# A change to a kernel

A Trainium2 kernel in Tile. Each change is traced through the code before it is run; then its result is given, and at the end why.

## The inputs

From the reference program:

~~~python
D_MODEL = 2048
BATCH = 1
SEQ = 256
DEPTH = 1
DEC_BATCH = 8
DEC_SEQ = 1
PAST_LEN = 2048
PAGE_SIZE = 128
HEAD_DIM = 64
ATT_WIDTH = D_MODEL // 2
N_Q_HEADS = ATT_WIDTH // HEAD_DIM
N_KV_HEADS = 4
GQA_GROUP = N_Q_HEADS // N_KV_HEADS
KV_WIDTH = N_KV_HEADS * HEAD_DIM
RWKV_WIDTH = D_MODEL - ATT_WIDTH
RWKV_HEADS = RWKV_WIDTH // HEAD_DIM
WINDOW = 128
BLOCK = 128
N_BUCKETS = 32
MAX_DISTANCE = 128
DECAY_LORA = 64
AAA_LORA = 64
GATE_LORA = 128
D_FF = 5504
ATT_COLS = ATT_WIDTH + 2 * KV_WIDTH
SHIFT_COLS = 3 * RWKV_WIDTH + DECAY_LORA + AAA_LORA + GATE_LORA
IN_COLS = ATT_COLS + SHIFT_COLS
RMS_EPS = 1e-5
GN_EPS = 64e-5
FFN_RES = 0.5
kernel_name = "hymba_swa_sink_rwkv7_macaron_step"
~~~

The reference program's inputs, by name, type and shape:

~~~text
x_prompt: float32 [1, 256, 2048]
x_sample: float32 [8, 1, 2048]
cache_k: float32 [1, 8, 128, 4, 64]
cache_v: float32 [1, 8, 128, 4, 64]
state_wkv: float32 [1, 8, 16, 64, 64]
state_shift: float32 [1, 8, 3328]
rel_bias: float32 [32, 16]
ffn1_norm: float32 [1, 2048]
ffn1_w_gate: float32 [1, 2048, 5504]
ffn1_w_up: float32 [1, 2048, 5504]
ffn1_w_down: float32 [1, 5504, 2048]
mix_norm: float32 [1, 2048]
w_in: float32 [1, 2048, 4864]
attn_sinks: float32 [1, 16]
shift_mu: float32 [1, 3328]
decay_w0: float32 [1, 1024]
decay_w2: float32 [1, 64, 1024]
aaa_a0: float32 [1, 1024]
aaa_a2: float32 [1, 64, 1024]
gate_g2: float32 [1, 128, 1024]
key_k: float32 [1, 1024]
key_a: float32 [1, 1024]
bonus_r_k: float32 [1, 16, 64]
ln_x_w: float32 [1, 1024]
ln_x_b: float32 [1, 1024]
w_out: float32 [1, 2048, 2048]
ffn2_norm: float32 [1, 2048]
ffn2_w_gate: float32 [1, 2048, 5504]
ffn2_w_up: float32 [1, 2048, 5504]
ffn2_w_down: float32 [1, 5504, 2048]
final_norm: float32 [2048]
~~~

## The kernel

This version passes the check below. Parts that the changes do not touch are left out, as marked.

~~~python
import math
from contextlib import ExitStack, nullcontext
import numpy as np
import concourse.bass as bass
import concourse.tile as tile
from concourse import mybir
F32 = mybir.dt.float32
F32R = mybir.dt.float32r
AF = mybir.ActivationFunctionType
ALU = mybir.AluOpType
AX = mybir.AxisListType
P = 128
NP = 256
NB = 8
T = NP + NB
D = 2048
KD = 16
FF = 5504
NF = 43
NPAIR = 8
NSH = 26
NIN = 38
HALF = (slice(0, 64), slice(64, 128))
PARTS = [8, 7, 7, 7, 7, 7]
BATCH = [2, 2, 2, 2]
CH, NRAW, NHL = 4, 6, 4
NACC, NM = 3, 5
NH, NQ, NT, NLD = 16, 8, 16, 8
ROW = 320
NWARM = 11
NGM, NKR, NUV, NTT, NBT = 10, 5, 3, 2, 5
LAG = (8, 8, 5, 8)
P1 = (1, 3, 1, 1)
P2 = (2, 4, 1, 1)
TURN = 4
HOP = 3
NSTEP = 3
DWAIT = (11, 13, 13, 7)
PW = (2, 1, 3, 3, 9)
PZ = (2, 4, 2, 4)
PX = (1, 2, 1, 1)
DL = 2
XA = 3
ROWS = ((0, 96), (96, 96), (192, 72))
ALPHA = math.exp(-0.5)
LKV = 26
SEQ = [('b', 0), ('b', 1), ('b', 2), ('kv', 0), ('kv', 1), ('kv', 2), ('kv', 3), ('q', 0), ('q', 1), ('q', 2), ('q', 3), ('b', 3), ('q', 4), ('q', 5), ('q', 6), ('q', 7)]
PASS = [[0, 1, 2, 3], [8, 9, 10, 11, 12, 13, 14, 15], [4, 5, 6, 7]]
VG1, VGM, VG2, VGF = 0, 16, 32, 48
VMU, VKK, VKA, VA0, VW0, VRK, VLW, VLB, VSK, VSD = 64, 90, 98, 106, 114, 122, 130, 138, 146, 162
NVEC = 163
CID, CBO, CCM, CMK = 0, 128, 256, 384
def body(tc, I, O):
    nc = tc.nc
    V, A, G, TE, SP = nc.vector, nc.scalar, nc.gpsimd, nc.tensor, nc.sync
    cnt = [0]
    big = [None]
    def uid(s):
        cnt[0] += 1
        return f"{s}{cnt[0]}"
    def tt(e, out, a, b, op):
        return e.tensor_tensor(out=out, in0=a, in1=b, op=op)
    def stt(out, a, s, b, op0, op1):
        return V.scalar_tensor_tensor(out=out, in0=a, scalar=s, in1=b, op0=op0, op1=op1)
    def ts(e, out, a, s1, op0, s2=None, op1=None):
        k = {} if op1 is None else dict(op1=op1)
        e.tensor_scalar(out=out, in0=a, scalar1=s1, scalar2=s2, op0=op0, **k)
    def act(out, in_, f, **k):
        return A.activation(out=out, in_=in_, func=f, **k)
    def bc(ap, shape):
        return ap.broadcast_to(list(shape))
    def mm(out, lhsT, rhs, start=True, stop=True, **k):
        return TE.matmul(out, lhsT, rhs, start=start, stop=stop, **k)
    def behind(i):
        tc.add_manual_dep(i.ins, big[0].ins.name, mybir.DependencyInfo(mybir.DependencyClass.NoSync, mybir.DependencyReason.SCHED_ONLY))
        return i
    tasks = []
    def tick(hold=()):
        for g in list(tasks):
            if g not in hold and next(g, tasks) is tasks:
                tasks.remove(g)
    def drain(only, hold=()):
        while any(g in only for g in tasks):
            tick(hold)
    def spawn(g):
        tasks.append(g)
        return g
    def pause(n):
        for _ in range(n):
            yield
    with ExitStack() as ctx:
        cp = ctx.enter_context(tc.tile_pool(name="cp", bufs=1))
        sp = ctx.enter_context(tc.tile_pool(name="sp", bufs=1))
        wp = ctx.enter_context(tc.tile_pool(name="wp", bufs=1))
        pp = ctx.enter_context(tc.tile_pool(name="pp", bufs=1, space=bass.MemoryType.PSUM))
        dp = ctx.enter_context(tc.tile_pool(name="dp", bufs=1, space=bass.MemoryType.DRAM))
        cur = [None]
        def blk(tag, n, dt=F32):
            t = sp.tile([P, n * ROW + (16 if tag == "e" else 0)], dt, tag=tag, bufs=1, name=uid(tag))
            return [t[:, j * ROW:j * ROW + T] for j in range(n)]
        def pairs(*rows):
            return [(t[j], t[j - 1]) for t in rows for j in range(len(t) - 1, 0, -2)]
        def tmp(shape=(P, T), dt=F32):
            pool, n = cur[0]
            return pool.tile(list(shape), dt, tag="t", bufs=n, name=uid("t"))
        def acc():
            return pp.tile([P, 512], F32, tag="acc", bufs=NACC, name=uid("acc"))
        def mp():
            return pp.tile([P, 512], F32, tag="m", bufs=NM, name=uid("m"))
        def chunk(src, n, e, ahead=True):
            w = n * P
            with tc.high_priority() if ahead else nullcontext():
                raw = wp.tile([P, CH * P], F32, tag="raw", bufs=NRAW, name=uid("raw"))
                hi = wp.tile([P, CH * P], F32R, tag="hi", bufs=NHL, name=uid("hi"))
                lo = wp.tile([P, CH * P], F32R, tag="lo", bufs=NHL, name=uid("lo"))
                SP.dma_start(raw[:, :w], src)
                A.copy(hi[:, :w], raw[:, :w])
                tt(e, lo[:, :w], raw[:, :w], hi[:, :w].bitcast(F32), ALU.subtract)
            return hi, lo
        def gemm(ps, src, xs, step=None, rng=None, ahead=True, ready=None):
            n = len(xs)
            for k0 in range(0, n, CH):
                k1 = min(n, k0 + CH)
                if rng and k0 not in rng:
                    continue
                hi, lo = ready or chunk(src[:, k0 * P:k1 * P], k1 - k0, V, ahead)
                for k in range(k0, k1):
                    xh, xl = xs[k]
                    c = slice((k - k0) * P, (k - k0 + 1) * P)
                    mm(ps[:, :T], hi[:, c], xh, k == 0, False)
                    mm(ps[:, :T], hi[:, c], xl, False, False)
                    big[0] = mm(ps[:, :T], lo[:, c], xh, False, k == n - 1)
                if step:
                    step()
        vec = cp.tile([P, NVEC], F32, name="vec")
        C = cp.tile([P, 512], F32, name="C")
        ss = cp.tile([P, NSH, NB], F32, name="ss")
        ones = cp.tile([P, P], F32, name="ones")
        G.memset(ones, 1.0)
        eps = cp.tile([P, 2], F32, name="eps")
        G.memset(eps[:, 0:1], 1e-5)
# ... lines 142 to 146 left out
        def vc(i):
            return vec[:, i:i + 1]
        class Norm:
            def __init__(self, col, to=None, sq=None, most=2, gains=None):
                self.gains = vec[:, col:col + KD] if gains is None else gains
                self.most, self.xs, self.sums = most, [], [[], []]
                self.to, self.sq, self.free = to, sq, []
            def split(self, x, pin=False):
                k = len(self.xs)
                g = self.gains[:, k:k + 1]
                hi, lo = self.to[k]
                keep = tc.keep_in_program_order if pin else lambda i: i
                ins = keep(act(hi, x, AF.Copy, scale=g))
                keep(stt(lo, x, g, hi.bitcast(F32), ALU.mult, ALU.subtract))
                self.xs.append((hi, lo))
                return ins
            def square(self, x, e=0, pin=False):
                if not (self.sums[0] or self.sums[1] or self.free):
                    self.free = list(self.sq)
                sq = self.free.pop(0)
                keep = tc.keep_in_program_order if pin else lambda i: i
                if e:
                    keep(tt(V, sq, x, x, ALU.mult))
                else:
                    keep(act(sq, x, AF.Square))
                self.sums[e].append(sq)
                if len(self.sums[e]) == self.most:
                    a, b, *c = self.sums[e]
                    keep(tt((G, V)[e], b, b, a, ALU.add))
                    self.sums[e] = [b, *c]
                    self.free.append(a)
            def rstd(self, r):
                ps = mp()
                p = self.sums[0] + self.sums[1]
                for i, q in enumerate(p):
                    mm(ps[:, :T], ones, q, i == 0, i == len(p) - 1)
                act(r, ps[:, :T], AF.Sqrt, scale=1.0 / D, bias=eps[:, 0:1])
                V.reciprocal(r, r)
                return r
        def early(pi):
            keep = tc.keep_in_program_order
            if pi == 1:
                keep(A.dma_start(vec, I["vec"]))
                keep(A.dma_start(C, I["cst"]))
                keep(A.dma_start(ss, I["shs"]))
        copies = [(n, c, b) for n, c in (("ks", "ck"), ("vs", "cv")) for b in range(NB)]
        def copy_one():
            n, c, b = copies.pop()
            tc.keep_in_program_order(A.dma_start(O[n][b, 0:127, :], I[c][b, 1:128, :]))
        lows = list(range(6))
        def low_one():
            q = lows.pop(0)
            for e, x in enumerate(chunk(I["low"][:, q * 512:(q + 1) * 512], CH, V)):
                A.dma_start(low[:, 2 * q:2 * q + 2, e], x.bitcast(F32).rearrange("p (k c) -> p k c", k=2))
        def hblock(nf):
            h = cur[0][0].tile([P, max(PARTS), 2, ROW], F32R, tag="h", bufs=2, name=uid("h"))
            return [(h[:, k, 1, :T], h[:, k, 0, :T]) for k in reversed(range(nf))]
        def ffn(nrm, xr, gu, dn, nxt, load, begin=None, side=None, ready=None, end=None):
            rstd = None
            f0 = 0
            for pi, nf in enumerate(PARTS):
                hs = hblock(nf)
                late = []
                if begin:
                    early(pi)
                first = pi == 0
                if first:
                    banks = [acc() for _ in range(NACC)] + [mp() for _ in range(NM)]
                    n0 = len(banks) // 2
                    for k in range(len(nrm.xs), CH):
                        at = load(k)
                    for k0 in range(0, KD, CH):
                        if begin and k0 + CH < KD:
                            begin(k0 // CH + 1)
                        xs = nrm.xs + [None] * (KD - len(nrm.xs))
                        for i, ps in enumerate(banks):
                            with tc.issue_after(at.ins) if begin and k0 == 0 < i else nullcontext():
                                gemm(ps, gu[i // 2, i % 2], xs, rng=(k0,), ahead=False, ready=ready)
                            ready = None
                            if i >= len(banks) - CH and k0 + CH < KD:
                                load(k0 + CH + i - len(banks) + CH)
                    for f in range(n0):
                        raw = [tmp(), tmp()]
                        V.tensor_copy(raw[0], banks[2 * f][:, :T])
                        A.copy(raw[1], banks[2 * f + 1][:, :T])
                        late.append((f, *raw))
                for f in range(f0 + n0 if first else f0, f0 + nf):
                    pgu = [acc(), acc()]
                    if first and f == n0:
                        sq = iter(range(KD))
                        def step():
                            for k in [x for _, x in zip(range(2), sq)]:
                                nrm.square(xr[k], k % 2, True)
                    else:
                        step = None
                    if begin and pi and copies:
                        copy_one()
                    if begin and pi > 2 and lows:
                        low_one()
                    if side and pi:
                        next(side, None)
                    for ps, w in zip(pgu, (gu[f, 0], gu[f, 1])):
                        gemm(ps, w, nrm.xs, step)
                    last = f == f0 + nf - 1
                    if rstd is None:
                        rstd = nrm.rstd(tmp())
                    late.append((f, *(x[:, :T] for x in pgu)))
                    now = [late.pop()]
                    for _ in range(len(late) if last else min(len(late), 2 if first and f == n0 + 1 else 1)):
                        now.append(late.pop(0))
                    for j, pg, pu in now:
                        E = V if last else G
                        g = tmp()
                        tt(V, g, pg, rstd, ALU.mult)
# ... lines 261 to 264 left out
                        tt(E, u, u, s, ALU.mult)
                        hi, lo = hs[j - f0]
                        A.copy(hi, u)
                        tt(E, lo, u, hi.bitcast(F32), ALU.subtract)
                if pi == len(PARTS) - 1:
                    nrm.xs = None
                for o in range(KD):
                    ps = acc()
                    gemm(ps, dn[o, :, f0 * P:(f0 + nf) * P], hs)
                    if end and pi == len(PARTS) - 1 and o == KD - 1:
                        end(ps, xr[o])
                        continue
                    stt(xr[o], ps[:, :T], 0.5, xr[o], ALU.mult, ALU.add)
                    if pi == len(PARTS) - 1:
                        nxt(o)
                f0 += nf
        def first_ffn(n2):
            def load(k0):
                return n1.split(xr[k0], True)
            def nxt(o):
                n2.split(xr[o])
                n2.square(xr[o])
                A.dma_start(xsp[o], xr[o])
            with tc.tile_pool(name="f1", bufs=1) as fp:
                cur[0] = (fp, NH)
                x0 = fp.tile([P, KD + T], F32, name="x0")
                A.dma_start(x0, I["x0"])
                n1 = Norm(VG1, pairs(*xs4), ob, gains=x0[:, 0:KD])
                xr = [x0[:, KD:]]
                at = load(0)
                with tc.issue_after(at.ins):
                    first = chunk(I["gu1"][0, 0][:, 0:CH * P], CH, V, False)
                for e, j0, j1 in ((A, 1, 2), (SP, 2, 4)):
                    xg = fp.tile([P, j1 - j0, T], F32, name=uid("x"))
                    e.dma_start(xg, I["xT"][:, j0:j1, :])
                    xr += [xg[:, j] for j in range(j1 - j0)]
                def more(q):
                    xg = fp.tile([P, 4, T], F32, tag="x", bufs=3, name=uid("x"))
                    tc.keep_in_program_order(A.dma_start(xg, I["xT"][:, q * 4:q * 4 + 4, :]))
                    xr.extend(xg[:, j] for j in range(4))
                ffn(n1, xr, I["gu1"], I["dn1"], nxt, load, more, None, first)
        def dec_state(fp, XR):
            n = 4
            keep = tc.keep_in_program_order
            shp = (P, n, 64)
            def bj(i):
                return bc(XR[:, i:i + 1, :], shp)
            for k in range(64 // n):
                r = slice(k * n, k * n + n)
                S, t1, t2 = (fp.tile(list(shp), F32, tag="sd", bufs=9, name=uid("sd")) for _ in range(3))
                SP.dma_start(S, I["st"][:, r, :])
                yield
                keep(tt(V, t1, bc(XR[:, 3, r].unsqueeze(2), shp), bj(4), ALU.mult))
                keep(tt(V, S, S, bj(1), ALU.mult))
                keep(tt(V, t2, bc(XR[:, 0, r].unsqueeze(2), shp), bj(2), ALU.mult))
                keep(tt(V, S, S, t2, ALU.subtract))
                keep(tt(V, S, S, t1, ALU.add))
                yield
                SP.dma_start(O["wkvs"][:, r, :], S)
        def mixing(n2, n3, XD, XR):
            with tc.tile_pool(name="mx", bufs=1) as mx:
                cur[0] = (mx, NT)
                return mixing_body(mx, n2, n3, XD, XR)
        def mixing_body(mx, n2, n3, XD, XR):
            def fix(shape, name):
                return mx.tile(list(shape), F32, name=name)
            def ring(shape, tag, bufs):
                return mx.tile(list(shape), F32, tag=tag, bufs=bufs, name=uid(tag))
            def load(src, shape):
                t = ring(shape, "ld", NLD)
                SP.dma_start(t, src)
                return t
            ident, bo, cm = C[:, CID:CID + P], C[:, CBO:CBO + P], C[:, CCM:CCM + P]
# ... lines 338 to 344 left out
            PJ = [fix((P, 268), f"pj{i}") for i in range(3)]
# ... lines 346 to 348 left out
            unit = fix((P, 32), "unit")
            for i in range(4):
                G.tensor_copy(unit[i * 32:i * 32 + 32, :], ident[i * 32:i * 32 + 32, i * 32:i * 32 + 32])
            half = vec[:, VKA:VKA + 24]
            ts(V, half, half, 0.5, ALU.mult)
            less = fix((P, 8), "less")
            ts(V, less, half[:, 0:8], -1.0, ALU.mult, 1.0, ALU.add)
            mu = vec[:, VMU:VMU + NSH]
            ts(V, nmu, mu, -1.0, ALU.mult, 1.0, ALU.add)
            tt(V, ss, ss, bc(mu.unsqueeze(2), (P, NSH, NB)), ALU.mult)
            qd = fix((P, 2, NB, 4), "qd")
            nbat = len(BATCH)
            scr = [dp.tile([BATCH[b] * 16, 1024], F32, tag=f"sa{b}", name=f"sa{b}") for b in range(nbat)]
            mixed = [None] * 16
            have = [False]
            def win(t):
                ps = acc()
                gemm(ps, I["win"][t], n2.xs, tick)
                if not have[0]:
                    n2.rstd(rs)
                    have[0] = True
                return ps
            def shifted(t, d):
                ps = win(t)
                pj = PJ[t % 3]
                with tc.high_priority():
                    tt(V, pj[:, 1:1 + T], ps[:, :T], rs, ALU.mult)
                G.tensor_copy(shc[:, t, :], pj[:, NP:NP + NB + 1])
                act(d[:, :NP], pj[:, 0:NP], AF.Copy, scale=vc(VMU + t))
                A.copy(d[:, NP:], ss[:, t, :])
                stt(d, pj[:, 1:1 + T], nmu[:, t:t + 1], d, ALU.mult, ALU.add)
                return d
            lor = blk("e", 2, F32R)
            gate = [mx.tile([P, T], F32R, name=f"gate{i}") for i in range(2)]
            def parts(src):
                return [load(src[:, e], (P, 256)).bitcast(F32R) for e in range(2)]
            class Batch:
                pass
            def c4(x):
                return x[:, :NP].rearrange("p (c t) -> p c t", c=4)
            def prep(p, bt, k, xrr, xk, xv):
                lw = parts(low[:, p])
                zp, ap = mp(), mp()
                for j, ps in enumerate((zp, ap)):
                    for i, w in enumerate(lw):
                        mm(ps[:, :T], w[:, j * P:(j + 1) * P], lor[j], i == 0, i == 1)
                sg, a = tmp(), tmp()
# ... lines 396 to 421 left out
                BK, KR = ring((P, 4, 3, 64), "bk", 2), ring((P, 3, 4, 64), "kr", NKR)
# ... lines 423 to 428 left out
                ts(G, XD[:, 6, p, :], kk[:, NP:T], 0.5, ALU.mult)
                for i, src in ((2, b), (3, xv), (4, kx), (5, xrr)):
                    G.tensor_copy(XD[:, i, p, :], src[:, NP:T])
                dq = rk[:, T:].rearrange("p (s b) -> p s b", s=2)
                tt(G, XD[:, 7, p, :], XD[:, 1, p, :], XD[:, 5, p, :], ALU.mult)
# ... lines 434 to 437 left out
                for e in range(2):
                    for h in range(2):
                        A.copy(bt.UV[HALF[1 - h], e:4:2, k, HALF[h]],
                               vp[HALF[e], :256].rearrange("p (c t) -> p c t", c=2)[:, :, HALF[h]])
                yield from pause(PW[2])
# ... lines 443 to 446 left out
                tt(V, bv, bps[:, :T], xv, ALU.mult)
                A.copy(rk[:, T:], bps[:, T:T + 2 * NB])
                bt.near += 1
                yield from pause(PX[0])
                while bt.near < bt.n:
                    yield
                gps = [mp(), mp()]
# ... lines 454 to 457 left out
                for h in range(2):
                    gm = ring((P, 4, P), "gm", NGM)
                    bt.Gm[k][h] = gm
                    tt(V, gm, gps[h].rearrange("p (c t) -> p c t", c=4), bc(msk.unsqueeze(1), (P, 4, P)), ALU.mult)
                    for blk in range(2):
                        x = blk * 32
                        SP.dma_start(
                            scr[bt.i].rearrange("(h b k c) (s t) -> h b k s c t", h=2, b=2, c=4, s=32)[h, blk, k],
                            gm[h * 64 + x:h * 64 + x + 32, :, x:x + 32])
                    if h:
                        st = [load(I["sT"][p, :, 4 * i:4 * i + 4], (P, 4, 64)) for i in range(2)]
                    yield
                kp = mp()
                for tb in range(2):
                    TE.transpose(kp[:, tb * P:(tb + 1) * P], KR[:, 0, 2 * tb:2 * tb + 2, :], ident)
                for e in range(2):
                    for h in range(2):
                        A.copy(KR[HALF[h], 0, e:4:2, :],
                               kp[HALF[e], :256].rearrange("p (c t) -> p c t", c=2)[:, :, HALF[h]])
                bp = mp()
# ... lines 478 to 480 left out
                BT = ring((P, 4, P), "BT", NBT)
                A.copy(BT[:, :, HALF[0]], bp[:, :, HALF[0]])
                for h in range(2):
                    A.copy(BT[HALF[h], :, HALF[1]], bp[HALF[1 - h], :, HALF[1]])
                bt.BT[k] = BT
                yield from pause(PX[1])
                gv, dps = mp(), mp()
                for i in range(NB):
                    c, g = i // 2, i % 2
                    for h in range(2):
                        r, o = HALF[h], HALF[1 - h]
                        mm(dps[r, 2 * i:2 * i + 2], st[i // 4][r, i % 4, :], XD[r, 6:8, p, i])
                        if h == g:
                            mm(gv[r, c * 64:c * 64 + 64], bt.Gm[k][h][o, c, 0:64], bt.UV[o, c, k, r])
                A.copy(KR[:, 2], gv[:, :256].rearrange("p (c t) -> p c t", c=4))
                dv = dps[:, 0:16].rearrange("p (b s) -> p s b", s=2)
                A.copy(XD[:, 0, p, :], dv[:, 0])
# ... lines 498 to 502 left out
            def newbatch(i):
                bt = Batch()
                n = BATCH[i]
                bt.i, bt.n, bt.left, bt.p0, bt.near = i, n, n, sum(BATCH[:i]), 0
                bt.KR, bt.bv = [None] * n, [None] * n
                bt.Gm = [[None, None] for _ in range(n)]
                bt.BT = [None] * n
                bt.UV = ring((P, 4, n, P), "uv", NUV)
                return bt
            def chain(bt):
# ... lines 513 to 518 left out
                X = ring((ng * nr, 32, 32), "X", 1)
                Y = ring((ng * nr, nj, 32), "Xt", 1)
# ... lines 521 to 524 left out
                TT = ring((P, n * 4, 64), "TT", NTT)
# ... lines 526 to 537 left out
                YT = X[:, 0:nj, :]
                V.transpose(YT, Y)
                W, PT = ring((P, n, 3, 64), "W", 1), ring((P, n, 3, 64), "PT", 1)
                TN = PT.rearrange("p k c t -> p (k c t)")[:, :n * 128].rearrange("p (m t) -> p m t", t=32)
# ... lines 542 to 570 left out
                N = ring((P, n, 4, 64), "N", 1)
# ... lines 572 to 617 left out
                S = N[:, :, 0, :]
                for c in range(1, 4):
# ... lines 620 to 629 left out
                    S = Sn
# ... lines 631 to 638 left out
            def turned():
                yield from pause(TURN)
                ps, xt = mp(), mp()
                for i in range(5):
                    TE.transpose((ps, xt)[i > 3][0:64, i % 4 * P:i % 4 * P + P], XD[:, i, :, :], ident)
                yield
                for h in range(2):
                    A.copy(XR[HALF[h], 0:4], ps[0:64].rearrange("p (c t) -> p c t", c=4)[:, :, HALF[h]])
                    A.copy(XR[HALF[h], 4], xt[0:64, HALF[h]])
                yield
# ... lines 649 to 693 left out
            kvn = [None] * 2
            def kvtask(w, p, xs):
                for h in range(2):
                    r = HALF[h]
                    A.dma_start(O[("kp", "vp")[w]][p, r], xs[h % len(xs)][r, P:NP])
                    G.tensor_copy(dkv[r, w, p, :], xs[h % len(xs)][r, NP:T])
                yield
                x = xs[0]
                tp = mp()
                TE.transpose(tp[0:8, 256:384], dkv[:, w, p, :], ident)
                if w:
                    for tb in range(2):
                        TE.transpose(tp[:, tb * P:(tb + 1) * P], x[:, tb * P:(tb + 1) * P], ident)
                    Vt[p] = kvb[4 + p][:, :256].rearrange("p (c t) -> p c t", c=2)
                    A.copy(Vt[p], tp[:, :256].rearrange("p (c t) -> p c t", c=2))
                if p == 0:
                    kvn[w] = tmp((8, 256))
                A.copy(kvn[w][:, p * P:(p + 1) * P], tp[0:8, 256:384])
                if p:
                    A.dma_start(O[("ks", "vs")[w]][:, 127, :], kvn[w])
# ... lines 714 to 728 left out
            def attend(t, q):
                p = t // 4
                G.tensor_copy(qd[:, p, :, t % 4], q[:, NP:T])
                bs = [load(I["bias"][(2 * p + h) * 4 + t % 4], (P, 256)) for h in range(2)]
                yield
                spp = [mp(), mp()]
# ... lines 735 to 741 left out
                mxv = ring((P, 4), "mxv", 6)
                for h, sps in enumerate(spp):
                    s1, s0 = sc[h]
                    head = (2 * p + h) * 4 + t % 4
# ... lines 746 to 751 left out
                for s1, s0 in sc:
# ... lines 753 to 755 left out
                    TE.transpose(tp[:, 2 * P:3 * P], s1[:, P:256], ident)
                    A.copy(s1, tp[:, 0:256])
                    V.tensor_copy(s0, tp[:, 256:384])
                yield
# ... lines 760 to 762 left out
                for i, a in ((0, 0), (1, P)):
                    for h in (1, 0):
                        r = HALF[h]
                        hold(mm(op[r, a:NP], Vt[p][:, i, r], pt[h][i], i == 0, i == 1))
                        hold = tc.keep_in_program_order
                A.copy(q[:, :NP], op[:, :NP])
                mixed[8 + t] = q
            sd = fix((P, P), "sd")
            odv = [None]
            qbs = [fix((P, NB, 2, 4), f"qb{p}") for p in range(2)]
            def dec_scores(p):
# ... lines 774 to 779 left out
                for b in range(0, NB, 4):
                    kcs = [load(I["kc"][p, b // 2 + i], (P, 2, P)) for i in range(2)]
                    yield from pause(DL)
                    if b == 0:
                        sps = mp()
                        sv = sps[:, :64].rearrange("p (h x) -> p h x", h=2)
                    for j in range(4):
                        x = (b + j) * 4
                        for r in HALF:
                            mm(sv[r, :, x:x + 4], kcs[j // 2][:, j % 2, r], qb[:, b + j])
                A.copy(sd.rearrange("p (h x) -> p h x", h=2)[:, :, p * 32:p * 32 + 32], sv)
            def dec_attend(att, scores):
                while any(g in tasks for g in scores):
                    yield
                st = sd
# ... lines 795 to 800 left out
                for h in range(2):
                    r = HALF[h]
                    mm(s2[r, P:P + 1], pr[r], ones[r, 0:1])
                bd = load(I["bd"], (P, 129))
                s = tmp((P, 129))
                mxv = ring((P, 4), "mxv", 6)
# ... lines 807 to 814 left out
                pt = sd
                A.copy(pt, tp[:, 0:P])
                pn = mp()
                mm(pn[:, 0:P], ones, dg)
# ... lines 819 to 827 left out
                ov, pv = (x[:, :P].rearrange("p (h x) -> p h x", h=2) for x in (op, pt))
                cvs = [load(I["cv"][b], (P, 256)) for b in range(2)]
                yield
                for b in range(NB):
                    for p in range(2):
                        c0 = p * 32 + b * 4
                        for h in range(2):
                            mm(ov[HALF[h], h, c0:c0 + 4], cvs[0][:, p * P:(p + 1) * P][:, HALF[h]], pv[:, h, c0:c0 + 4])
                    cvs.pop(0)
                    if b + 2 < NB:
                        cvs.append(load(I["cv"][b + 2], (P, 256)))
                    if b % 2:
                        yield
                of = od.rearrange("p a b i -> p (a b i)")
                for h in range(2):
                    r = HALF[h]
                    tt(V, of[r], ov[r, h, :], of[r], ALU.add)
                odv[0] = od
            la = shifted(0, tmp())
            act(la[0:64, :], la[0:64, :], AF.Tanh)
            for r, x in zip(HALF, lor):
                A.copy(x[0:64], la[r])
                tt(V, x[64:128], la[r], x[0:64].bitcast(F32), ALU.subtract)
            sgl = shifted(1, tmp())
            act(sgl, sgl, AF.Tanh, scale=0.5)
            ts(G, sgl, sgl, 0.5, ALU.mult, 0.5, ALU.add)
            A.copy(gate[0], sgl)
            tt(V, gate[1], sgl, gate[0].bitcast(F32), ALU.subtract)
            bat, att, bts, scores = [], [], [], []
            for kind, i in SEQ:
                if kind == "b":
                    bt = newbatch(i)
                    for k in range(BATCH[i]):
                        p = bt.p0 + k
                        x = [shifted(2 + 3 * p + j, tmp()) for j in range(3)]
                        spawn(prep(p, bt, k, *x))
                    bat.append(spawn(chain(bt)))
                    bts.append(bt)
                    if len(bat) == len(BATCH):
                        A.dma_start(O["sh"], shc)
                elif kind == "kv":
                    w, p = i // 2, i % 2
                    ps = win(LKV + i)
                    if w:
                        xs = (tmp(),)
                        with tc.high_priority():
                            tt(V, xs[0], ps[:, :T], rs, ALU.mult)
                    else:
                        xs = (kvb[p],)
                        kT[p] = xs[0]
                        with tc.high_priority():
                            tt(V, xs[0], ps[:, :T], rs, ALU.mult)
                    spawn(kvtask(w, p, xs))
                else:
                    ps = win(LKV + 4 + i)
                    q = ob[i]
                    with tc.high_priority():
                        stt(q, ps[:, :T], 0.125, rs, ALU.mult, ALU.mult)
                    att.append(spawn(attend(i, q)))
                    if i % 4 == 3:
                        scores.append(spawn(dec_scores(i // 4)))
                    if len(att) == 8:
                        att.append(spawn(dec_attend(list(att), scores)))
            n2.xs = None
            xr = blk("x1", 8) + blk("x0", 8)
            for o in range(XA):
                SP.dma_start(xr[o], xsp[o])
            def split(i, to):
                hi, lo = to
                n = T if i < 8 else NP
                A.copy(hi[:, :n], mixed[i][:, :n])
                tt((G, V)[i % 2], lo[:, :n], mixed[i][:, :n], hi[:, :n].bitcast(F32), ALU.subtract)
                mixed[i] = (hi, lo)
            def need(ks):
                return [g for i, g in enumerate(bat) if any(k // 2 == i for k in ks)] + (att[:8] if max(ks) > 7 else [])
            k0 = 0
            late = []
            more = blk("e", 2, F32R)
            n3.to = pairs(blk("y", 8, F32R))
            for pi, ks in enumerate(PASS):
                drain(need(ks))
                if ks[0] > 7:
                    late.append(blk("kv", 6, F32R))
                to = pairs(*(late + [xs4[1], more] if ks[0] > 7 else xs4[:1]))
                with tc.high_priority():
                    for k, t in zip(ks, to):
                        split(k, t)
                if ks[0] > 7:
                    drain(att)
                    with tc.high_priority():
                        for k in ks:
                            hi, lo = mixed[k]
                            src = odv[0][:, (k - 8) // 4, :, k % 4]
                            A.copy(hi[:, NP:], src)
                            tt((G, V)[k % 2], lo[:, NP:], src, hi[:, NP:].bitcast(F32), ALU.subtract)
                for o in range(KD):
                    if not pi and o + XA < KD:
                        behind(SP.dma_start(xr[o + XA], xsp[o + XA]))
                    ps = acc()
                    gemm(ps, I["wout"][o, :, k0 * P:(k0 + len(ks)) * P], [mixed[k] for k in ks], tick)
                    with tc.high_priority():
                        tt(V, xr[o], ps[:, :T], xr[o], ALU.add)
                    if pi == len(PASS) - 1 and o < CH:
                        n3.split(xr[o])
                for k in ks:
                    mixed[k] = None
                k0 += len(ks)
            drain(list(tasks))
            n3.to += pairs(blk("o", 8, F32R), *late, xs4[1], more)
            return xr
        def second_ffn(n3, xr, XR):
            fin = Norm(VGF, most=3)
            def load(k):
                if k >= CH:
                    n3.split(xr[k], True)
            with tc.tile_pool(name="f2", bufs=1) as fp:
                cur[0] = (fp, NH)
                ys = [fp.tile([P, 4, T], F32, tag="y", bufs=4, name=uid("y")) for _ in range(4)]
                rt = fp.tile([P, 48], F32, name="rt")
                sq = fp.tile([P, NQ, T], F32, name="sq")
                n3.sq = fin.sq = [sq[:, j] for j in range(NQ)]
                def nxt(o):
                    fin.square(xr[o])
                    if o == 0:
                        act(rt[:, 7:8], fin.sums[0][0][:, 0:1], AF.Sqrt)
                    act(ys[o // 4][:, o % 4], xr[o], AF.Copy, scale=vc(VGF + o))
                def last(ps, x):
                    a, b = slice(0, 176), slice(176, T)
                    q = fin.free.pop(0)
                    u, w = fin.sums[0]
                    tt(G, w, w, u, ALU.add)
                    stt(x[:, a], ps[:, a], 0.5, x[:, a], ALU.mult, ALU.add)
                    stt(x[:, b], ps[:, b], 0.5, x[:, b], ALU.mult, ALU.add)
                    tt(V, q[:, b], x[:, b], x[:, b], ALU.mult)
                    act(q[:, a], x[:, a], AF.Square)
                    fin.sums[0] = [w, q]
                    act(ys[3][:, 3], x, AF.Copy, scale=vc(VGF + KD - 1))
                side = dec_state(fp, XR)
                ffn(n3, xr, I["gu2"], I["dn2"], nxt, load, None, side, end=last)
                assert next(side, side) is side
                p, ident = fin.sums[0], C[:, CID:CID + P]
                assert len(p) == 2
                sm, rp, again = mp(), mp(), acc()
                turn, keep = [mp(), acc(), mp()], tc.keep_in_program_order
                todo = [(j, o) for j in range(3) for o in range(4)]
                def sums(i):
                    for j, (c, n) in enumerate(ROWS):
                        keep(mm(sm[0:n, j:j + 1], p[i][:, c:c + n], ones[:, 0:1], i + j == 0, i == 1, skip_group_check=True))
                def turns(k):
                    for _ in range(k):
                        j, o = todo.pop(0)
                        c, n = ROWS[j]
                        keep(TE.transpose(turn[j][0:n, o * P:o * P + P], ys[2][:, o, c:c + n], ident))
                def spread(to):
                    for j, (c, n) in enumerate(ROWS):
                        keep(TE.transpose(to[:, c:c + n], bc(rt[0:n, j:j + 1], (n, P)), ident[0:n, 0:n]))
                sums(0)
                turns(5)
# ... lines 986 to 989 left out
                yt = fp.tile([P, 3, 512], F32, name="yt")
# ... lines 991 to 994 left out
                turns(3)
                ends = [(rt[0:n, j:j + 1], turn[j][0:n, :], yt[0:n, j], O["yt"][c:c + n]) for j, (c, n) in enumerate(ROWS)]
                r, x, y, o = ends[0]
                act(y, x, AF.Copy, scale=r)
                SP.dma_start(o, y)
                r, x, y, o = ends[1]
                ts(V, y, x, r, ALU.mult)
                SP.dma_start(o, y)
                A.copy(rb, again[:, :T])
                r, x, y, o = ends[2]
                act(y, x, AF.Copy, scale=r)
                A.dma_start(o, y)
                for e, q, o, n, r in ((V, SP, 0, 1, rp[:, :T]), (V, A, 1, 3, rp[:, :T]), (G, SP, 4, 4, rb), (V, A, 12, 4, rp[:, :T])):
                    y = ys[o // 4][:, o % 4:o % 4 + n]
                    tt(e, y, y, bc(r.unsqueeze(1), (P, n, T)), ALU.mult)
                    d = min(o, 8)
                    q.dma_start(O["yT"][:, d:d + n, :], y)
        low = dp.tile([P, NPAIR + len(BATCH), 2, 256], F32, tag="low", name="low")
        xsp = [dp.tile([P, T], F32, tag=f"xsp{o}", name=f"xsp{o}") for o in range(KD)]
        xs4 = [blk(f"x{i}", 8, F32R) for i in (3, 2, 1, 0)]
        kvb, ob, yb = blk("kv", 6), blk("o", 8), blk("y", 8)
        n2, n3 = Norm(VGM, pairs(*xs4), ob), Norm(VG2)
        first_ffn(n2)
        with tc.tile_pool(name="dx", bufs=1) as dx:
            XD = dx.tile([P, 8, NPAIR, NB], F32, name="XD")
            XR = dx.tile([P, 5, 64], F32, name="XR")
            second_ffn(n3, mixing(n2, n3, XD, XR), XR)
OUTS = dict(yT=(P, 12, T), yt=(T, 512), kp=(2, P, P), vp=(2, P, P), ks=(NB, P, 256), vs=(NB, P, 256),
            wkvp=(NPAIR, P, 64), wkvs=(P, 64, 64), sh=(P, NSH, NB + 1))
def _sources():
    att, o = 1536, []
    t = lambda s: np.arange(s, s + P)
    o += [t(att + 3072), t(att + 3200)]
    for p in range(8):
        o += [t(att + j * 1024 + p * P) for j in range(3)]
    o += [t(1024), t(1152), t(1280), t(1408)]
    for q in range(8):
        o.append(_qcols(q))
    return np.concatenate(o)
def _qcols(t):
    p, i = t // 4, t % 4
    return np.concatenate([np.arange(h * 64, h * 64 + 64) for h in (8 * p + i, 8 * p + 4 + i)])
def _buckets():
    n = np.arange(0, 129)
    large = 16 + (np.log(np.maximum(n, 1) / 16.0) / math.log(8.0) * 16).astype(np.int64)
    return np.where(n < 16, n, np.minimum(large, 31))
def layout(i):
# ... lines 1042 to 1044 left out
    for n in (1, 2):
        f = lambda w: w.reshape(KD, P, NF, P).transpose(2, 1, 0, 3).reshape(NF, P, D)
        a[f"gu{n}"] = c(np.stack([f(i[f"ffn{n}_w_gate"][0]), f(i[f"ffn{n}_w_up"][0])], 1))
        a[f"dn{n}"] = c(i[f"ffn{n}_w_down"][0].reshape(NF, P, KD, P).transpose(2, 1, 0, 3).reshape(KD, P, FF))
    a["x0"] = c(np.concatenate([i["ffn1_norm"][0].reshape(KD, P).T, a["xT"][:, 0]], 1))
    cols = _sources()
    a["win"] = c(i["w_in"][0][:, cols].reshape(KD, P, NIN, P).transpose(2, 1, 0, 3).reshape(NIN, P, D))
    rows = np.concatenate([1024 + k * P + np.arange(P) if k < 8 else _qcols(k - 8) for ks in PASS for k in ks])
    a["wout"] = c(i["w_out"][0][rows].reshape(KD, P, KD, P).transpose(2, 1, 0, 3).reshape(KD, P, D))
    v = lambda x: x.reshape(-1, P).T
# ... lines 1055 to 1067 left out
    w2, a2 = (i[n][0].reshape(64, 8, P) for n in ("decay_w2", "aaa_a2"))
    low = np.stack([np.concatenate([x, x], 0) for x in (w2, a2)], 2).reshape(P, 2 * 8 * P)
    a["low"] = c(np.concatenate([low, i["gate_g2"][0]], 1))
    bk = _buckets()
    dist = P + np.arange(P)[:, None] - np.arange(2 * P)[None, :]
# ... lines 1073 to 1082 left out
def unlay(o):
    y = o["yT"].transpose(2, 1, 0).reshape(T, 12 * P)
    y = np.concatenate([y[:, :8 * P], o["yt"], y[:, 8 * P:]], 1)
    kv = lambda x: np.ascontiguousarray(x.reshape(2, 2, 64, P).transpose(3, 0, 1, 2)).reshape(1, 1, P, 4, 64)
    wp = o["wkvp"].reshape(16, 64, 64).transpose(0, 2, 1)[None, None]
    ws = o["wkvs"].reshape(2, 8, NB, 64, 64).transpose(2, 1, 0, 3, 4).reshape(1, NB, 16, 64, 64)
    sh = np.empty((9, NSH * P), np.float32)
    sh[:, _sources()[:NSH * P] - 1536] = o["sh"].transpose(2, 1, 0).reshape(9, NSH * P)
    c = np.ascontiguousarray
    return (c(y[None, :NP]), c(y[NP:, None]), kv(o["kp"]), kv(o["vp"]), c(wp), c(sh[None, None, 0]),
            c(o["ks"].reshape(1, NB, P, 4, 64)), c(o["vs"].reshape(1, NB, P, 4, 64)), c(ws), c(sh[None, 1:]))
def kernel(**inputs):
    import concourse.bacc as bacc
    from concourse.bass_utils import run_bass_kernel_spmd
    arrays = layout({k: np.asarray(v) for k, v in inputs.items()})
    nc = bacc.Bacc("TRN2", target_bir_lowering=False, num_devices=1, dynamic_dma_scratch_size=1024)
    I = {k: nc.dram_tensor("in_" + k, v.shape, mybir.dt.from_np(v.dtype), kind="ExternalInput").ap()
         for k, v in arrays.items()}
    O = {k: nc.dram_tensor("out_" + k, s, F32, kind="ExternalOutput").ap() for k, s in OUTS.items()}
    with tile.TileContext(nc, schedule_with_timeline_sim=True) as tc:
        body(tc, I, O)
    r = run_bass_kernel_spmd(nc, [{"in_" + k: v for k, v in arrays.items()}], core_ids=[0])
    return unlay({k: np.asarray(r.results[0]["out_" + k]) for k in OUTS})
~~~

## The check

Each version is built for the chip and then run in the instruction-level simulator with its race detector on. The run must end, and the outputs must be finite and agree with the reference within bounds. A version can fail by a data race, a semaphore race, a deadlock, NaN or inf, wrong values, a read of memory that it has not written, or a refusal by the build. The simulator fills memory that was never written with NaN and refuses most reads of bytes that still belong to an earlier tile. Tile gives a tile its slot at its first write; tiles of one tag take their slots in the order in which the code first writes them, while other ready work may be reordered; a deadlock over slots is found when the kernel is built.

## Change 1, to the kernel above

~~~diff
--- before.py
+++ after.py
@@ -44,6 +44,7 @@
 ROWS = ((0, 96), (96, 96), (192, 72))
 ALPHA = math.exp(-0.5)
 LKV = 26
+AHEAD = range(3, 30)
 SEQ = [('b', 0), ('b', 1), ('b', 2), ('kv', 0), ('kv', 1), ('kv', 2), ('kv', 3), ('q', 0), ('q', 1), ('q', 2), ('q', 3), ('b', 3), ('q', 4), ('q', 5), ('q', 6), ('q', 7)]
 PASS = [[0, 1, 2, 3], [8, 9, 10, 11, 12, 13, 14, 15], [4, 5, 6, 7]]
 VG1, VGM, VG2, VGF = 0, 16, 32, 48
@@ -117,13 +118,13 @@
                 A.copy(hi[:, :w], raw[:, :w])
                 tt(e, lo[:, :w], raw[:, :w], hi[:, :w].bitcast(F32), ALU.subtract)
             return hi, lo
-        def gemm(ps, src, xs, step=None, rng=None, ahead=True, ready=None):
+        def gemm(ps, src, xs, step=None, rng=None, ahead=True, ready=None, kept=None):
             n = len(xs)
             for k0 in range(0, n, CH):
                 k1 = min(n, k0 + CH)
                 if rng and k0 not in rng:
                     continue
-                hi, lo = ready or chunk(src[:, k0 * P:k1 * P], k1 - k0, V, ahead)
+                hi, lo = kept if kept and k1 == n else ready or chunk(src[:, k0 * P:k1 * P], k1 - k0, V, ahead)
                 for k in range(k0, k1):
                     xh, xl = xs[k]
                     c = slice((k - k0) * P, (k - k0 + 1) * P)
@@ -193,11 +194,6 @@
         def copy_one():
             n, c, b = copies.pop()
             tc.keep_in_program_order(A.dma_start(O[n][b, 0:127, :], I[c][b, 1:128, :]))
-        lows = list(range(6))
-        def low_one():
-            q = lows.pop(0)
-            for e, x in enumerate(chunk(I["low"][:, q * 512:(q + 1) * 512], CH, V)):
-                A.dma_start(low[:, 2 * q:2 * q + 2, e], x.bitcast(F32).rearrange("p (k c) -> p k c", k=2))
         def hblock(nf):
             h = cur[0][0].tile([P, max(PARTS), 2, ROW], F32R, tag="h", bufs=2, name=uid("h"))
             return [(h[:, k, 1, :T], h[:, k, 0, :T]) for k in reversed(range(nf))]
@@ -241,8 +237,6 @@
                         step = None
                     if begin and pi and copies:
                         copy_one()
-                    if begin and pi > 2 and lows:
-                        low_one()
                     if side and pi:
                         next(side, None)
                     for ps, w in zip(pgu, (gu[f, 0], gu[f, 1])):
@@ -278,6 +272,27 @@
                     if pi == len(PARTS) - 1:
                         nxt(o)
                 f0 += nf
+        def split_early(fp):
+            todo = [(I["win"][t][:, 12 * P:], [kept[t - AHEAD[0], :, e] for e in range(2)]) for t in AHEAD]
+            todo = [(I["low"][:, q * 512:(q + 1) * 512], [low[:, 2 * q:2 * q + 2, e] for e in range(2)]) for q in range(6)] + todo
+            raw, parts = [], []
+            while todo or raw or parts:
+                if parts:
+                    to, both = parts.pop()
+                    for d, x in zip(to, both):
+                        SP.dma_start(d, x.bitcast(F32) if len(d.shape) == 2 else x.bitcast(F32).rearrange("p (k c) -> p k c", k=2))
+                if raw:
+                    to, x = raw.pop()
+                    hi, lo = (fp.tile([P, CH * P], F32R, tag=n, bufs=2, name=uid(n)) for n in ("eh", "el"))
+                    A.copy(hi, x)
+                    tt(V, lo, x, hi.bitcast(F32), ALU.subtract)
+                    parts.append((to, (hi, lo)))
+                if todo:
+                    src, to = todo.pop(0)
+                    x = fp.tile([P, CH * P], F32, tag="er", bufs=2, name=uid("er"))
+                    SP.dma_start(x, src)
+                    raw.append((to, x))
+                yield
         def first_ffn(n2):
             def load(k0):
                 return n1.split(xr[k0], True)
@@ -302,7 +317,9 @@
                     xg = fp.tile([P, 4, T], F32, tag="x", bufs=3, name=uid("x"))
                     tc.keep_in_program_order(A.dma_start(xg, I["xT"][:, q * 4:q * 4 + 4, :]))
                     xr.extend(xg[:, j] for j in range(4))
-                ffn(n1, xr, I["gu1"], I["dn1"], nxt, load, more, None, first)
+                side = split_early(fp)
+                ffn(n1, xr, I["gu1"], I["dn1"], nxt, load, more, side, first)
+                assert next(side, side) is side
         def dec_state(fp, XR):
             n = 4
             keep = tc.keep_in_program_order
@@ -361,9 +378,20 @@
             scr = [dp.tile([BATCH[b] * 16, 1024], F32, tag=f"sa{b}", name=f"sa{b}") for b in range(nbat)]
             mixed = [None] * 16
             have = [False]
+            early = {}
+            def fetch(t):
+                if t not in AHEAD:
+                    return
+                if not early:
+                    early[None] = sp.tile([P, 8 * ROW], F32, tag="o", bufs=1, name=uid("o"))
+                x = early[None][:, t % 2 * 8 * P:(t % 2 + 1) * 8 * P]
+                with tc.high_priority():
+                    SP.dma_start(x.rearrange("p (e c) -> p e c", e=2), kept[t - AHEAD[0]])
+                early[t] = [x[:, e * CH * P:(e + 1) * CH * P].bitcast(F32R) for e in range(2)]
             def win(t):
                 ps = acc()
-                gemm(ps, I["win"][t], n2.xs, tick)
+                fetch(t + 1)
+                gemm(ps, I["win"][t], n2.xs, tick, kept=early.get(t))
                 if not have[0]:
                     n2.rstd(rs)
                     have[0] = True
@@ -854,6 +882,7 @@
             A.copy(gate[0], sgl)
             tt(V, gate[1], sgl, gate[0].bitcast(F32), ALU.subtract)
             bat, att, bts, scores = [], [], [], []
+            ob = None
             for kind, i in SEQ:
                 if kind == "b":
                     bt = newbatch(i)
@@ -880,6 +909,7 @@
                     spawn(kvtask(w, p, xs))
                 else:
                     ps = win(LKV + 4 + i)
+                    ob = ob or blk("o", 8)
                     q = ob[i]
                     with tc.high_priority():
                         stt(q, ps[:, :T], 0.125, rs, ALU.mult, ALU.mult)
@@ -1010,6 +1040,7 @@
                     d = min(o, 8)
                     q.dma_start(O["yT"][:, d:d + n, :], y)
         low = dp.tile([P, NPAIR + len(BATCH), 2, 256], F32, tag="low", name="low")
+        kept = dp.tile([len(AHEAD), P, 2, CH * P], F32, tag="kept", name="kept")
         xsp = [dp.tile([P, T], F32, tag=f"xsp{o}", name=f"xsp{o}") for o in range(KD)]
         xs4 = [blk(f"x{i}", 8, F32R) for i in (3, 2, 1, 0)]
         kvb, ob, yb = blk("kv", 6), blk("o", 8), blk("y", 8)
~~~

### Trace

1. The hunks in order.
- `AHEAD = range(3, 30)`: 27 values, t = 3..29.
- `gemm(..., kept=None)`: for the last chunk (k1 == n) the pair `kept` replaces `chunk`.
- `lows`/`low_one` and their call in `ffn` are removed.
- `split_early(fp)`: new generator; pool f1 tags "er", "eh", "el", 2 buffers each of [P, 512]; writes DRAM `low` and `kept`.
- `first_ffn`: passes `side` and asserts that it is exhausted.
- `mixing_body`: dict `early` and `fetch(t)`, which takes one tile of sp tag "o" (bufs=1) with two halves chosen by t % 2; `win` calls `fetch(t + 1)` and passes `early.get(t)`.
- `ob = None`, later `ob = ob or blk("o", 8)`: another tile of tag "o".
- `kept`: DRAM tile [27, P, 2, 512].

2. Does the generator finish? `todo` has 6 + 27 = 33 items. Trip 1 loads item 0. Trip 2 splits item 0 and loads item 1. Trip 3 stores item 0, splits item 1 and loads item 2. Trip 33 loads item 32, trip 34 splits it and trip 35 stores it, so there are 35 yields. `if side and pi: next(side, None)` runs once per f with pi ≥ 1: the first part has f0 = 0 and nf = 8, and the other five parts have 7 each, giving 35. The assert's 36th call finds the generator ended and returns `side`. The assertion holds.

3. Shapes in `split_early`. `kept[t - 3, :, e]` is [P, 512], two dims, so the flat bitcast goes out. `low[:, 2*q:2*q+2, e]` is [P, 2, 256], three dims, so the rearranged form goes out, as `low_one` did. The source `I["win"][t][:, 12 * P:]` is 2048 - 1536 = 512 columns. The split is the same ScalarE copy and VectorE subtract as in `chunk`. All operands are SBUF or DRAM; no PSUM is involved.

4. Space in f1. Added per partition: 6 × 2048 = 12288 bytes. The printed other tiles there are x0 at (16+264)*4 = 1120, x tiles of 1056 and 2112, and tag "x" 3 × 4224 = 12672. That makes 29248 bytes beside the common "t" and "h" tiles. f2 holds sd 9 × 1024 = 9216, ys 16896, rt 192 and sq 8448 = 34752 beside the same "t" and "h", with dx open as well. f1 does not exceed that printed sum.

5. Is the `fetch` layout right? The "o" tile has 8*320 = 2560 floats. Each half is 1024 floats, so the halves cover 0..2047. The view "p (e c)" with e = 2 gives [P, 2, 512], matching `kept[t - 3]`. The tiles come back as hi and lo of 512. gemm with n = 16 uses them at k0 = 12, where c = (k - 12)*P. Indices match.

6. Is the old "o" tile free at the first fetch? It holds the squares of n2. `fetch(3)` happens in `win(2)`. `n2.rstd(rs)` is traced in `win(0)`, when `have[0]` is False, and its matmuls are the last printed reads of those squares. The new tile's first write waits for their release and all of them precede it. That handover closes.

7. Which order do the `win` calls take? SEQ gives b0, b1, b2, kv0..3, q0..3, b3, q4..7. After t = 0 and 1, b0 is t = 2..7, b1 is 8..13, b2 is 14..19. Then kv is 26..29, q0..q3 is 30..33, and b3 (p = 6, 7) is t = 2 + 18 .. 2 + 23 = 20..25. Then come 34..37. The sequence jumps, while `fetch(t + 1)` assumes successive t.

8. Trips around the jump. `win(19)` fetches 20 into half 0. `win(26)` finds no `early[26]`, so it falls back to `chunk`, and fetches 27 into half 1. `win(27)` fetches 28 into half 0, over tile 20's data. `win(28)` fetches 29 into half 1. `win(29)` calls `fetch(30)`, which returns. Later `win(20)` takes `early.get(20)`, an AP on half 0, which now holds tile 28's chunk. The last 512 input rows of projection tile 20 would then use a KV tile's weights: finite, wrong data. This is certain if the kernel reaches that point.

9. Does it reach that point? At q0, `ob = ob or blk("o", 8)` makes a new tile on tag "o" with bufs=1. Its first write is `stt(q, ps[:, :T], 0.125, rs, ...)` for t = 30. That write needs the slot of `early[None]`. A release depends on all accessors of the tile, so which accessors come later?

10. In b3, `win(20)` runs `fetch(21)`. `early` is not empty, so no new tile is made and `x = early[None][:, ...]` writes the old one. `win(20)` also reads it through `early[20]`. `win(21)` to `win(25)` read it too, and `fetch(22)` to `fetch(26)` write it. The old tile's release therefore waits for b3's matmuls, all written after q0..q3.

11. Could the b3 matmuls run ahead of the blocked stt? They need a tile of tag "acc", with NACC = 3, and tiles of one tag are first written in code order. `win(30)`, `win(31)` and `win(32)` take three acc slots. Each is freed only after its stt reads it, and every one of these stt writes a slice of the new "o" tile. `win(33)` needs a fourth acc slot and gets none, and the acc of `win(20)` comes after it. The cycle is: stt q0 needs slot "o"; slot "o" needs the matmuls of `win(20..25)`; those need acc slots; the acc slots need stt q0. `tc.high_priority()` changes ranking only and frees no slot.

12. Other tasks do not break the cycle. No spawned task printed frees an acc tile held by a q projection, since `ps` is read only by that stt. Rebinding `ob` does not end the life of `early[None]`. The left-out lines of `attend`, `chain` and `prep` cannot free these three acc tiles earlier, because the stt itself is the required reader.

13. Remaining place: is `ob = None` harmful by making `ob` local to `mixing_body`? The printed uses there come after the assignment, and `first_ffn` uses the outer name. Left-out lines are not guessed at.

14. Ranking. Two faults are certain: the overwritten half for tile 20 (wrong values), and the slot cycle between the old "o" tile and the new one. The cycle is met at scheduling, when the kernel is built, before any value exists. The forecast is a deadlock over slots "o" and "acc", with wrong values only if the builder somehow let it through.

Verdict before the run: it deadlocks (chance of passing: 3 in 100).

### Result

The version deadlocked.

~~~text
DeadlockException: Deadlock detected!
Tile x13002_15957 (needed by I-15959, InstDMACopy from kernel.py::924) is waiting for a slot of tag 'x1' of pool 'sp' (bufs=1); all of that tag's slots are held by x14_110.
Tile TT2983_15874 (needed by I-15875, InstMemset from kernel.py::555) is waiting for a slot of tag 'TT' of pool 'mx' (bufs=2); all of that tag's slots are held by TT2411_12678, TT2584_13697.
Tile ld2742_14485 (needed by I-14486, InstDMACopy from kernel.py::352) is waiting for a slot of tag 'ld' of pool 'mx' (bufs=8); all of that tag's slots are held by ld2611_13864, ld2612_13866, ld2637_13993, ld2638_13995, ld2674_14164, ld2675_14166, ld2722_14408, ld2723_14410.
Tile o2605_13823 (needed by I-13824, InstTensorScalarPtr from kernel.py::65) is waiting for a slot of tag 'o' of pool 'sp' (bufs=1); all of that tag's slots are held by o2081_10873.
Tile acc2667_14135 (needed by I-14142, InstMatmult from kernel.py::74) is waiting for a slot of tag 'acc' of pool 'pp' (bufs=3); all of that tag's slots are held by acc2591_13739, acc2606_13825, acc2632_13954.
Tile hi2714_14363 (needed by I-14366, InstTensorCopy from kernel.py::118) is waiting for a slot of tag 'hi' of pool 'wp' (bufs=4); all of that tag's slots are held by hi2669_14137, hi2677_14169, hi2693_14227, hi2699_14254.
Tile raw2783_14711 (needed by I-14714, InstDMACopy from kernel.py::117) is waiting for a slot of tag 'raw' of pool 'wp' (bufs=6); all of that tag's slots are held by raw2713_14362, raw2724_14412, raw2744_14489, raw2767_14596, raw2773_14627, raw2776_14654.
Tile PT2771_14616 (needed by I-14617, InstTensorTensor from kernel.py::63) is waiting for a slot of tag 'PT' of pool 'mx' (bufs=1); all of that tag's slots are held by PT2574_13601.
If the tiles on a line above must be live at the same time, raise bufs= for their tag or give some of them another tag.
  line 1133, in kernel: with tile.TileContext(nc, schedule_with_timeline_sim=True) as tc:
~~~

## Trying a fix

Steps 9 to 11 found it: o2605 is the q tile and o2081 the `early[None]` tile, kept by b3; acc2591, acc2606 and acc2632 belong to q0 to q2, and acc2667 is q3's. Prefetching must end before q0 and, by step 8, follow `SEQ`.

~~~diff
--- before.py
+++ after.py
@@ -45,5 +45,5 @@
 ALPHA = math.exp(-0.5)
 LKV = 26
-AHEAD = range(3, 30)
+AHEAD = (*range(3, 20), *range(26, 30))
 SEQ = [('b', 0), ('b', 1), ('b', 2), ('kv', 0), ('kv', 1), ('kv', 2), ('kv', 3), ('q', 0), ('q', 1), ('q', 2), ('q', 3), ('b', 3), ('q', 4), ('q', 5), ('q', 6), ('q', 7)]
 PASS = [[0, 1, 2, 3], [8, 9, 10, 11, 12, 13, 14, 15], [4, 5, 6, 7]]
@@ -274,5 +274,5 @@
                 f0 += nf
         def split_early(fp):
-            todo = [(I["win"][t][:, 12 * P:], [kept[t - AHEAD[0], :, e] for e in range(2)]) for t in AHEAD]
+            todo = [(I["win"][t][:, 12 * P:], [kept[AHEAD.index(t), :, e] for e in range(2)]) for t in AHEAD]
             todo = [(I["low"][:, q * 512:(q + 1) * 512], [low[:, 2 * q:2 * q + 2, e] for e in range(2)]) for q in range(6)] + todo
             raw, parts = [], []
@@ -381,5 +381,5 @@
             early = {}
             def fetch(t):
-                if t not in AHEAD:
+                if t not in AHEAD or t in early:
                     return
                 if not early:
@@ -387,9 +387,9 @@
                 x = early[None][:, t % 2 * 8 * P:(t % 2 + 1) * 8 * P]
                 with tc.high_priority():
-                    SP.dma_start(x.rearrange("p (e c) -> p e c", e=2), kept[t - AHEAD[0]])
+                    SP.dma_start(x.rearrange("p (e c) -> p e c", e=2), kept[AHEAD.index(t)])
                 early[t] = [x[:, e * CH * P:(e + 1) * CH * P].bitcast(F32R) for e in range(2)]
             def win(t):
                 ps = acc()
-                fetch(t + 1)
+                fetch(26 if t == 19 else t + 1)
                 gemm(ps, I["win"][t], n2.xs, tick, kept=early.get(t))
                 if not have[0]:
~~~

The last access to the old "o" tile becomes `win(29)`, before q0, and b3 splits its own chunks. Tiles 19 and 26 use opposite halves, and `win(25)` cannot fetch 26 again. The generator has 27 items and needs 29 of 35 trips. The `kept` indices run from 0 to 20, and no SBUF tile is added. What remains is a hidden fault in slot order, which the deadlock may have masked. Chance of passing: 84 in 100.

The patched version passed the check.

The pass confirms that the slot cycle is gone and that the retained prefetches give values within bounds; the patched version was not run on a chip. No run tested the call-order edit or the `t in early` guard alone. The patch cures the fault and gives up prefetching t = 20..25, six of 27. The literal `26 if t == 19` and the ranges in `AHEAD` must be checked whenever `SEQ` changes.

## Why change 1 failed

With `bufs=1`, the last access to a tile must not depend on work that comes behind the next tile's blocked first write. This follows from the check's slot rules: a slot is given at the first write, and tiles of one tag are first written in code order. Before the change the squares and the q projections shared one `ob` tile, so no second tile competed for its slot during mixing.

The trace in hindsight. The forecast was right, and steps 9 to 11 decided it. One figure is short: step 4's sum for f2 leaves out the printed tile `yt`, [P, 3, 512], which is 6144 bytes, so the printed tiles there come to 40896 bytes and not 34752. Its conclusion that f1 does not exceed f2 stands all the more. Recounted: 33 items give 35 yields against 5 × 7 calls, and f1's printed sum is 29248 bytes.

Step 8's second fault, tile 20's half overwritten by tile 28, was not run, as no program was built. The patched version does not have it: 20..25 are not fetched, and `win(19)` fetches 26 into half 0 while tile 19 is in half 1.

To carry over. When a change puts a prefetch buffer on a tag whose slot a later tile also needs, walk the real call order and check that the buffer's last access does not wait for the later tile's first write, either directly or through the slots of another tag. An access written after that first write needs the check. Also check that `t + 1` is really the next call.
